# A change to a kernel

A Trainium2 kernel in raw Bass. Each change is traced through the code before it is run; then its result is given, and at the end why.

## The inputs

From the reference program:

~~~python
D_MODEL = 1024
BATCH = 1
SEQ = 512
DEPTH = 2
SSM_GROUP = 16
N_GROUPS = D_MODEL // SSM_GROUP
SSM_STATE = 64
N_HEADS = 16
HEAD_DIM = D_MODEL // N_HEADS
ATTN_DIM = N_HEADS * HEAD_DIM
D_FF = 4 * D_MODEL
Q_BLOCK = 128
N_A_LAYERS = DEPTH // 2
N_B_LAYERS = DEPTH - N_A_LAYERS
RMS_EPS = 1e-6
DT_MIN = 1e-3
DT_MAX = 1e-1
DEPTH_2 = 1
MEM_LEN = 256
DIFF_HEADS = 8
DIFF_HEAD_DIM = 64
DIFF_V_DIM = 2 * DIFF_HEAD_DIM
DIFF_QK_WIDTH = DIFF_HEADS * 2 * DIFF_HEAD_DIM
DIFF_WIDTH = DIFF_HEADS * DIFF_V_DIM
CONV_WIDTH = D_MODEL
CONV_K = 3
MEM_HEADS = 4
MEM_HEAD_DIM = 256
MEM_WIDTH = MEM_HEADS * MEM_HEAD_DIM
N_BRANCH = 3
D_FF_2 = 4 * D_MODEL
NORM_EPS = 1e-6
MASK_VALUE = -1e30
SPLIT_SIZES = (DIFF_QK_WIDTH, DIFF_QK_WIDTH, DIFF_WIDTH, 3 * CONV_WIDTH, MEM_WIDTH, N_BRANCH * D_MODEL)
SPLIT_POINTS = tuple(int(v) for v in np.cumsum(SPLIT_SIZES)[:-1])
PROJ_WIDTH = int(sum(SPLIT_SIZES))
_drawn_inputs = setup_inputs
def setup_inputs(seed=0):
    out = dict(first_inputs(seed))
    for name, value in second_inputs(seed + 1).items():
        if name != "x":
            out[name + "_2"] = value
    return out
def setup_inputs(seed=0):
    import zlib
    import numpy as np
    out = dict(_drawn_inputs(seed))
    spreads = {}
    factors = {'ssm_a_re': 64.0,
     'norm_mem_g_2': 8.0,
     'q_norm_g_2': 6.577,
     'k_norm_g_2': 6.163,
     'lam_k1_2': 2.997,
     'lam_q2_2': 24.141,
     'lam_k2_2': 64.0,
     'subln_g_2': 11.855,
     'mq_norm_g_2': 8.0,
     'mk_norm_g_2': 8.0,
     'norm_mlp_g_2': 3.802}
    for name, (base, spread) in spreads.items():
        noise = np.random.default_rng([zlib.crc32(name.encode()), seed]).standard_normal(out[name].shape)
        drawn = base * np.exp(spread * noise) if base else spread * noise
        out[name] = __import__('jax').numpy.asarray(drawn.astype(out[name].dtype))
    for name, factor in factors.items():
        out[name] = (out[name] * factor).astype(out[name].dtype)
    return out
~~~

## The kernel

This version passes the check below. Parts that the changes do not touch are left out, as marked.

~~~python
import math
from contextlib import ExitStack
import numpy as np
import concourse.bass as bass
from concourse import mybir
F32 = mybir.dt.float32
F32R = mybir.dt.float32r
ACT = mybir.ActivationFunctionType
ALU = mybir.AluOpType
AX = mybir.AxisListType
P = 128
D = 1024
L = 512
KC = D // P
TB = L // P
# ... lines 16 to 35 left out
STAGES = [("glu", 16)]
# ... lines 37 to 44 left out
FIRST, COUNT, NSLAB = {}, dict(STAGES), 0
for _n, _c in STAGES:
    FIRST[_n] = NSLAB
    NSLAB += _c
RAW = 4
MEM_SLABS, MEM_PAIRS, MEM_ROWS = 16, 8, 4
VECS = ["mlp0", "mix1", "kv", "mlp1", "final", "mix_2", "memg", "mlp_2", "cw0", "cw1", "cw2", "bg0", "bg1", "bg2"]
COLS = ["bf", "qg", "kg", "sub", "mq0", "mq1", "mk0", "mk1", "sgn"]
# ... lines 53 to 55 left out
class Slab:
    def __init__(self, at, idx, it, body):
        self.at, self.idx, self.it, self.body = at, idx, it, body
    def done(self, d=0):
        n = self.at + d + 1
        return n if self.it is None else self.it * self.body + n
    def raw_full(self, d=0):
        n = 16 * ((self.at + d) // RAW + 1)
        return n if self.it is None else self.it * (16 * self.body // RAW) + n
# ... lines 65 to 70 stand in the diff
    def up(self, sem, by=1):
        self.n[sem] = self.n.get(sem, 0) + by
        return self.now(sem)
    def now(self, sem, d=0):
        n = self.n.get(sem, 0) + d
        return n if self.it is None or not self.per.get(sem) else self.it * self.per[sem] + n
def loop(eng, cnt, times, per):
    before = {s: cnt.n.get(s, 0) for s in per}
    with eng.Fori(0, times) as it:
        cnt.it, cnt.per = it, per
        yield it
        cnt.it, cnt.per = None, {}
# ... lines 83 to 85 left out
def slabs(eng, cnt, name, per, body=4, peel=0):
    first, count = FIRST[name], COUNT[name]
# ... lines 88 to 99 left out
def two_blocks(nc, a):
    ctx = ExitStack()
    base = 16512
    KB = 1024
    def at(name, off, shape, dt=F32):
        return nc.alloc_sbuf_tensor_at(name, [P] + list(shape), dt, offset=base + off)
# ... lines 106 to 111 left out
    XH, XL = at("x_hi", P1 * KB, [KC, L], F32R), at("x_lo", (P1 + 16) * KB, [KC, L], F32R)
    AH, AL = at("a_hi", P2 * KB, [KC, L], F32R), at("a_lo", (P2 + 16) * KB, [KC, L], F32R)
    QH, QL = at("q_hi", P3 * KB, [KC, L], F32R), at("q_lo", (P3 + 16) * KB, [KC, L], F32R)
    KH, KL = at("k_hi", P4 * KB, [KC, L], F32R), at("k_lo", (P4 + 16) * KB, [KC, L], F32R)
    VH2, VL2 = at("v2_hi", P2 * KB, [TB, D], F32R), at("v2_lo", (P2 + 16) * KB, [TB, D], F32R)
    NE = TB * (TB + 1) // 2 * P
# ... lines 118 to 127 left out
    D_E = [at(f"dif_e{i}", (48 + 5 * i) * KB, [NE]) for i in range(2)]
# ... lines 129 to 145 left out
    S = ss("ssm_s", G * NK * 4, [G, NK])
# ... lines 147 to 181 left out
    RB = sm("rms", [L])
    T, T2, SQ, ACC, PSQ = (sm(n, [L]) for n in ("t", "t2", "sq", "acc", "psq"))
    VAL = at("val", (P2 + 28) * KB, [L])
    ident = sm("ident", [P])
    onesr, bo64 = sm("ones", [P], F32R), sm("ones64", [P], F32R)
# ... lines 187 to 193 stand in the diff
    vec = {n: VECT[:, i, :] for i, n in enumerate(VECS)}
    col = {n: COLT[:, i:i + 1] for i, n in enumerate(COLS)}
    lamv = at("lam_v", (P4 + 31) * KB, [4 * HD])
    mx, sums, rs = sm("mx", [2, TB]), sm("sums", [2, TB]), sm("rs", [2, TB])
    lam2, nlam, epsc = sm("lam2", [2]), sm("nlam", [1]), sm("epsc", [len(PERS) + 1])
    vec["final_mix"] = sm("final_mix", [KC])[:]
    MBUF = (T, VAL, at("val2", (P2 + 24) * KB, [L]), at("val3", (P2 + 30) * KB, [L]))
# ... lines 201 to 213 left out
    with ctx:
        LIN = [pb("lin0"), pb("lin1")]
# ... lines 216 to 219 left out
        TRP = ctx.enter_context(nc.psum_tensor("tr", [P, 2 * 512], F32))
        TR = [TRP[:, 0:512], TRP[:, 512:1024], pb("tr2")]
        AUX = TR[2]
# ... lines 223 to 237 left out
        s_used, s_evac = sem("slab_used"), sem("slab_evac")
        s_x, s_hid = sem("x_ready"), sem("hid_ready")
        s_t, s_h = sem("t_ready"), sem("h_ready")
# ... lines 241 to 243 left out
        s_ss, s_ms, s_v, s_rt = sem("sumsq_ready"), sem("meansq_ready"), sem("var_ready"), sem("root_ready")
        s_sig, s_sq, s_tp = sem("sig_ready"), sem("square_ready"), sem("transposed")
        s_const = sem("consts_ready")
        s_sqh = sem("square_hi")
# ... lines 248 to 251 left out
        s_ph, s_pl, s_o, s_oh = sem("probs_hi"), sem("probs_lo"), sem("attn_out"), sem("attn_hi")
# ... lines 253 to 279 left out
        def _(sp):
# ... lines 281 to 320 left out
            def z_load(h):
                sp.wait_ge(s_zd[h], 16 * CH)
                sp.dma_start(ZB[:, h * KC // ZP:(h + 1) * KC // ZP, :],
                             a["z"][h * D // ZP:(h + 1) * D // ZP].rearrange("(n p) t -> p n t", p=P)).then_inc(s_zb[h], 16)
# ... lines 325 to 340 left out
            def forget_rows(pair, par):
# ... lines 342 to 347 left out
                for r, (dst, src) in enumerate(((FQB, FPH), (FQB, FPL), (FKB, FNH), (FKB, FNL))):
                    sp.dma_start(dst[f + r:f + r + 1, par, :].bitcast(F32), src[h:h + 1, :].bitcast(F32)).then_inc(s_frow[par], 16)
            qkv0 = FIRST["fox_qkv"]
            first, last = (qkv0 + 6) // RAW * RAW, -(-(qkv0 + 30) // RAW) * RAW
# ... lines 352 to 367 left out
        def _(pe):
            c = Counts()
            def linear(sl, xh, xl, cols=L, mid=None, ready=None, mid_at=3):
                b = (sl.at) % 2
                pe.wait_ge(s_lo, sl.done())
                if sl.at >= 2:
                    pe.wait_ge(s_evac, sl.done(-2))
                out = LIN[b][:, 0:cols]
# ... lines 376 to 382 stand in the diff
                    nc.tensor.matmul(out, WH[:, b, w], xl[:, k, 0:cols], start=False, stop=False)
                    last = nc.tensor.matmul(out, WL[:, b, w], xh[:, k, 0:cols], start=False, stop=(k == KC - 1))
                last.then_inc(s_used, 1)
            def mean_square(cols=L, wait=True):
                pe.wait_ge(s_ss, c.up(s_ss))
                nc.tensor.matmul(AUX[:, 0:cols], onesd, ACC[:, 0:cols], start=True, stop=True).then_inc(s_ms, 1)
            def chunks(n=KC, per=1):
                x0 = c.now(s_x)
                c.up(s_x, n)
                return lambda k: x0 + per * (k + 1)
            def stage(name, xh, xl, cols=L, ready=None, norm=False, mid=None, mid_at=3):
                first = ready is not None
                second = None
                for sl in slabs(pe, c, name, {}, peel=int(first)):
# ... lines 397 to 401 left out
                    first = False
            mem_at = [0]
            def memory(n):
                for i in range(mem_at[0], mem_at[0] + n):
                    slab, k = divmod(i, KC)
                    pair, half = divmod(slab, 2)
                    bank = MB_OF[pair]
                    if k == 0:
                        pe.wait_ge(s_mw[slab % RAW], 16 * (slab // RAW + 1))
# ... lines 411 to 468 left out
            def within(b):
                pe.wait_ge(s_mt[b % 2], 16 * CH * (b // 2 + 1))
                if WB[b] in MB_OF:
                    pe.wait_ge(s_mread, max(p for p in range(MEM_PAIRS - 1) if MB_OF[p] is WB[b]) + 1)
# ... lines 473 to 505 left out
            def glu_part(sl, chunks_of):
# ... lines 507 to 513 left out
                if chunks_of[-1] == KC - 1:
                    last.then_inc(s_used, 1)
# ... lines 516 to 523 left out
            def mlp(name):
                ready = chunks()
                hid0 = c.now(s_hid)
                buf = [(AH, AL), (QH, QL)]
                for part in ("up0", "up1", "down0", "up2", "down1", "up3", "down2", "down3"):
                    q = int(part[-1])
                    if part[:-1] == "up":
                        stage(f"{name}.{part}", XH, XL, L, ready, True)
                        ready = None
# ... lines 533 to 537 left out
            def to_keys(name, xh, xl, cols=L, blocks=TB, first=None, behind=None):
                def turn(t, x_seen):
                    pe.wait_ge(s_x, x_seen)
                    for b in range(blocks):
                        last = nc.tensor.transpose(TR[0][:, b * P:(b + 1) * P], t[:, b * P:(b + 1) * P], ident[:])
                    last.then_inc(s_tp, 1)
                before = None
                for sl in slabs(pe, c, name, {s_x: 4}, peel=1):
# ... lines 546 to 552 stand in the diff
                    c.up(s_x)
                def last_turn():
                    pe.wait_ge(s_evac, FIRST[name] + COUNT[name])
                    turn(T2, c.now(s_x, -1))
                return last_turn
            stage("fox_f", AH, AL, L, chunks(2 * KC, 2))
# ... lines 559 to 580 left out
            def causal_values(out, vh, vl, ph, pl, cols):
                for kb in range(TB):
# ... lines 583 to 585 left out
                    dst = out[:, kb * P:L]
# ... lines 587 to 619 left out
            def fox_o_part(sl, chunks_of):
# ... lines 621 to 630 left out
                if chunks_of[-1] == KC - 1:
                    last.then_inc(s_used, 1)
# ... lines 633 to 669 left out
            for i in range(2, COUNT["fox_o"]):
                linear(Slab(FIRST["fox_o"] + i, i, None, 0), QH, QL)
            mlp("mlp2")
            def final_mean_squares():
                pe.wait_ge(s_xcomb, 1)
                nc.tensor.matmul(AUX[:], onesd, SQ[:], start=True, stop=True).then_inc(s_ms, 1)
                nc.tensor.matmul(TR[1][:], onesd, ACC[:], start=True, stop=True).then_inc(s_ms, 1)
            def square_sums(out, ones, hi, start=True, stop=True):
# ... lines 678 to 697 stand in the diff
                    for i, qb in enumerate(bank):
                        n, q = (qb + 1) * P, slice(qb * P, (qb + 1) * P)
                        nc.tensor.matmul(CS[qb], QH[rows, h, q], KH[rows, h, 0:n], start=(i == 0), stop=False)
                        nc.tensor.matmul(CS[qb], QH[rows, h, q], KL[rows, h, 0:n], start=False, stop=False)
                        nc.tensor.matmul(CS[qb], QL[rows, h, q], KH[rows, h, 0:n], start=False, stop=False)
# ... lines 703 to 705 left out
                    last.then_inc(s_sc, 1)
            dif_x0 = c.now(s_x)
            def first_scores():
                pe.wait_ge(s_x, dif_x0 + 2 * KC + 1)
                dif_scores(0, 0)
# ... lines 711 to 718 stand in the diff
                square_sums(AUX, onesr, HSQH)
            for h in range(DH):
                linear(Slab(FIRST["conv"] + 3 * h, 3 * h, None, 0), XH, XL, mid=head_mean_square if h else tail, mid_at=2 if h else 3)
                linear(Slab(FIRST["conv"] + 3 * h + 1, 3 * h + 1, None, 0), XH, XL)
                if h == 0:
                    pe.wait_ge(s_x, c.now(s_x))
                causal_transposes(D_E[0])
# ... lines 726 to 766 left out
            def mem_scores(h):
                for qb in range(TB):
                    q = slice(qb * P, (qb + 1) * P)
                    for j in range(2):
                        ch = 2 * h + j
                        nc.tensor.matmul(MS[qb], KH[:, ch, q], MKH[:, ch, :], start=(j == 0), stop=False)
                        nc.tensor.matmul(MS[qb], KH[:, ch, q], MKL[:, ch, :], start=False, stop=False)
                        last = nc.tensor.matmul(MS[qb], KL[:, ch, q], MKH[:, ch, :], start=False, stop=(j == 1))
# ... lines 775 to 787 stand in the diff
                if h + 1 < MH:
                    pe.wait_ge(s_x, mem_x0 + 2 * (h + 2))
                    mem_scores(h + 1)
                for qb in range(TB):
                    pe.wait_ge(s_p, c.up(s_p))
                    for kb in range(MB):
                        last = nc.tensor.transpose(TR[kb][:, qb * P:(qb + 1) * P], M_E[:, qb, kb * P:(kb + 1) * P], ident[:])
# ... lines 795 to 812 left out
        def _(act):
            c = Counts()
            def split_hi(sl):
                if sl.at + 2 >= NSLAB: return
                b, r = (sl.at + 2) % 2, (sl.at + 2) % RAW
                act.wait_ge(s_raw[r], sl.raw_full(2))
                if sl.at >= 0:
                    act.wait_ge(s_used, sl.done())
                nc.scalar.activation(WH[:, b, :], raw[:, r, :], ACT.Copy).then_inc(s_hi, 1)
            def f32(ap):
                return ap.bitcast(F32)
            def hi(dst, src, scale=1.0):
                nc.scalar.activation(dst, src, ACT.Copy, scale=scale).then_inc(s_h, 1)
            def root(y, ms, per=D, ready=s_ms):
                act.wait_ge(ready, c.up(ready))
                i = PERS.index(per) if per else len(PERS)
                nc.scalar.activation(y, ms, ACT.Abs_reciprocal_sqrt, bias=epsc[:, i:i + 1]).then_inc(s_rt, 1)
                c.up(s_rt)
            def root_and_half_square(y, ms, t, per):
                root(y, ms, per)
                act.wait_ge(s_rt, c.now(s_rt))
                nc.scalar.activation(t, y, ACT.Square, scale=0.5 ** 0.5).then_inc(s_rt, 1)
                c.up(s_rt)
            act.dma_start(T2[:, 0:5 * G], a["ssm_s"]).then_inc(s_in[0], 16)
# ... lines 837 to 840 left out
            for dst, name in ((Cre, "c_re"), (Cim, "c_im")):
                act.dma_start(dst[:], a[name]).then_inc(s_in[4], 16)
# ... lines 843 to 846 left out
            for h in range(2):
                g = slice(h * G // 2, (h + 1) * G // 2)
                nc.scalar.activation(USQ[:, g, :], U[:, g, :], ACT.Square).then_inc(s_usq, 1)
            def mem_read(p):
# ... lines 851 to 855 left out
                nc.scalar.activation(mem_stage[p], MB_OF[p][:], ACT.Copy).then_inc(s_mread, 1)
            top, bot = slice(0, NS), slice(NS, P)
            act.wait_ge(s_pow, 1)
            for first, x, y in ((0, XT, YT), (1, XTP, YTP)):
                if first:
                    act.wait_ge(s_in[2], 16)
                    act.wait_ge(s_me, 16)
                    for k in range(KC):
                        nc.scalar.activation(ME[:, k, :], ME[:, k, :], ACT.Copy, scale=vec["memg"][:, k:k + 1]).then_inc(s_mex, 1)
                j = slice(first, first + CH)
                nc.scalar.activation(x[top], LR[top, j, :], ACT.Copy).then_inc(s_xt, 1)
                nc.scalar.activation(x[bot], LI[bot, j, :], ACT.Copy).then_inc(s_xt, 1)
                nc.scalar.activation(y[top], LI[top, j, :], ACT.Copy, scale=-1.0).then_inc(s_xt, 1)
                nc.scalar.activation(y[bot], LR[bot, j, :], ACT.Copy).then_inc(s_xt, 1)
# ... lines 870 to 941 left out
            def mlp(name, next_gain, squares=False):
                buf = (AH, QH)
# ... lines 944 to 962 left out
            def keys(name, dst, blocks=TB, behind=None):
                for sl in slabs(act, c, name, {s_tp: 4}, peel=int(behind is not None)):
                    split_hi(sl)
                    if behind is not None and sl.idx == 0:
                        behind()
                    act.wait_ge(s_tp, c.up(s_tp))
                    hi(dst[:, 0:blocks, bass.ds(sl.chunk() * P, P)], TR[0][:, 0:blocks * P].rearrange("p (b d) -> p b d", b=blocks))
# ... lines 970 to 975 left out
            def fox_q_hi(j):
                act.wait_ge(s_evac, fox_slab(j).done())
                for par in range(2):
                    hi(FQB[HALF[par], par, :], T[HALF[par], :])
                    nc.scalar.activation(FQA[HALF[par], par, :], T[HALF[par], :], ACT.Copy).then_inc(s_dup, 1)
            def fox_k_hi(j):
                act.wait_ge(s_evac, fox_slab(j).done())
                for par in range(2):
                    hi(FKA[HALF[par], par, :], T[HALF[par], :])
                    nc.scalar.activation(FKA[HALF[1 - par], par, :], T[HALF[par], :], ACT.Copy).then_inc(s_dup, 1)
# ... lines 986 to 993 left out
            def causal_exps(E, comp=0):
                for bank in BANKS:
                    act.wait_ge(s_mx, c.up(s_mx))
                    for qb in bank:
                        nc.scalar.activation(E[:, E_OFF[qb]:E_OFF[qb] + (qb + 1) * P], CS[qb], ACT.Exp, bias=mx[:, comp, qb:qb + 1],
                                             accum_out=sums[:, comp, qb:qb + 1]).then_inc(s_e, 1)
            def causal_hi(dst):
                act.wait_ge(s_tp, c.up(s_tp))
                for bank, n in ((0, L), (1, L), (2, 2 * P)):
                    nc.scalar.activation(dst[:, bank * L:bank * L + n], TR[bank][:, 0:n], ACT.Copy).then_inc(s_ph, 1)
            FOLD = (SQ, PSQ)
            def fox_fold(par):
                act.wait_ge(s_o, c.up(s_o))
                nc.scalar.activation(FOLD[par][0:HD, :], TR[0][HD:P, :], ACT.Copy).then_inc(s_fold, 1)
            def fox_out(par, ch):
                act.wait_ge(s_sum, 2 * ch + par + 1)
                nc.scalar.activation(QH[HALF[par], ch, :], ACC[HALF[par], :], ACT.Copy).then_inc(s_oh, 1)
# ... lines 1011 to 1040 left out
            def residual_hi(name, g):
                for sl in slabs(act, c, name, {}):
                    split_hi(sl)
                    act.wait_ge(s_evac, sl.done())
                    hi(row(XH, sl.chunk()), row(R, sl.chunk()), gain(g, sl.chunk()))
            act.wait_ge(s_v, c.up(s_v))
            nc.scalar.activation(lam2[:], lam2[:], ACT.Exp).then_inc(s_rt, 1)
            c.up(s_rt)
            residual_hi("fox_o", "mlp1")
            act.wait_ge(s_gfm, 1)
            mlp("mlp2", (("final_mix", XH),), True)
# ... lines 1052 to 1082 stand in the diff
            for h in range(DH):
                conv = [Slab(FIRST["conv"] + 3 * h + i, 3 * h + i, None, 0) for i in range(3)]
                if h:
                    causal_exps(D_E[1], 1)
                    root_and_half_square(ACC[:], AUX[:], T2[:], 2 * HD)
                    dif_out(h - 1)
                split_hi(conv[0])
                split_hi(conv[1])
                causal_hi(D_PH)
                if h + 1 < DH:
                    causal_exps(D_E[0], 0)
                split_hi(conv[2])
# ... lines 1095 to 1103 stand in the diff
                if i == 0:
                    act.wait_ge(s_evac, FIRST["conv"] + COUNT["conv"])
                    act.wait_ge(s_o, c.now(s_o))
                    act.wait_ge(s_mst, 16 * MEM_PAIRS)
                    act.dma_start(MX[:], a["mem"]).then_inc(s_memin, 16)
# ... lines 1109 to 1114 left out
            def mixed(name, b):
                for sl in slabs(act, c, name, {s_mg: 2}, peel=1):
                    split_hi(sl)
                    if sl.idx % 2 == 0:
                        act.wait_ge(s_evac, sl.done())
                        nc.scalar.activation(SQ[:], T[:], ACT.Sigmoid, bias=gain(b, sl.chunk(2))).then_inc(s_sig, 1)
# ... lines 1121 to 1130 left out
            def conv_out():
                act.wait_ge(s_krt, 1)
                for sl in slabs(act, c, "conv_o", {s_mg: 2, s_kt: 1, s_km: 1, s_kn: 1}):
                    split_hi(sl)
                    h = sl.chunk(4)
                    if sl.idx % 2 == 0:
                        act.wait_ge(s_evac, sl.done())
                        nc.scalar.activation(SQ[:], T[:], ACT.Sigmoid, bias=gain("bg1", sl.chunk(2))).then_inc(s_sig, 1)
                    else:
                        c.up(s_mg)
                    if sl.idx % 4 == 0:
                        act.wait_ge(s_kt, c.up(s_kt))
                        nc.scalar.activation(KSQ[:], heads(KR, h), ACT.Square).then_inc(s_ksq, 1)
                    if sl.idx % 4 == 1:
                        for mb in range(MB):
                            v = bass.ds(h * 2 * P, 2 * P) if not isinstance(h, int) else slice(2 * h * P, 2 * (h + 1) * P)
                            nc.scalar.activation(MVH[:, mb, v], VR[:, mb, v], ACT.Copy, scale=KEYR[:, mb:mb + 1]).then_inc(s_vhi, 1)
                    if sl.idx % 4 == 2:
                        act.wait_ge(s_km, c.up(s_km))
                        nc.scalar.activation(KACC[:], AUX[:, 0:ML], ACT.Abs_reciprocal_sqrt, bias=epsc[:, 1:2]).then_inc(s_kroot, 1)
                    if sl.idx % 4 == 3:
                        act.wait_ge(s_kn, c.up(s_kn))
                        nc.scalar.activation(heads(MKH, h), heads(KR, h), ACT.Copy).then_inc(s_khi, 1)
            conv_out()
            def mem_exps():
                for qb in range(TB):
                    if qb % 2 == 0:
# ... lines 1158 to 1164 stand in the diff
                for kb in range(MB):
                    nc.scalar.activation(M_PH[:, kb, :], TR[kb][:], ACT.Copy).then_inc(s_ph, 1)
                if h + 1 < MH:
                    mem_exps()
                split_hi(Slab(FIRST["mem_g"] + 2 * h + 1, 2 * h + 1, None, 0))
                for j in range(2):
                    act.wait_ge(s_o, c.up(s_o))
                    nc.scalar.activation(KH[:, 2 * h + j, :], MO[j][:], ACT.Copy).then_inc(s_oh, 1)
            act.wait_ge(s_evac, FIRST["mem_g"] + COUNT["mem_g"])
# ... lines 1174 to 1182 left out
        def _(dve):
            c = Counts()
            TT, STT, TS = nc.vector.tensor_tensor, nc.vector.scalar_tensor_tensor, nc.vector.tensor_scalar
# ... lines 1186 to 1190 left out
            def split_lo(sl):
                if sl.at + 2 >= NSLAB: return
                b, r = (sl.at + 2) % 2, (sl.at + 2) % RAW
                dve.wait_ge(s_hi, sl.done(2))
                TT(WL[:, b, :], raw[:, r, :], f32(WH[:, b, :]), ALU.subtract).then_inc(s_lo, 1)
            def lo(dst, src, h, ready, scale=1.0):
                dve.wait_ge(s_h, c.up(s_h))
                STT(out=dst, in0=src, scalar=scale, in1=f32(h), op0=ALU.mult, op1=ALU.subtract).then_inc(ready, 1)
                c.up(ready)
# ... lines 1200 to 1204 left out
            def split_read():
                dve.wait_ge(s_x, c.now(s_x))
# ... lines 1207 to 1213 left out
            def minus_inv_rms(y, ms, cols, per):
                t = T2[:, 0:cols]
                dve.wait_ge(s_rt, c.up(s_rt, 2))
                after(STT(out=t, in0=ms, scalar=EPS * per / D, in1=t, op0=ALU.add, op1=ALU.mult))
                after(STT(out=y, in0=t, scalar=-1.5, in1=y, op0=ALU.add, op1=ALU.mult))
# ... lines 1219 to 1363 left out
            def mlp(name, next_gain):
                hid = ((AH, AL), (QH, QL))
                for part in ("up0", "up1", "down0", "up2", "down1", "up3", "down2", "down3"):
# ... lines 1367 to 1369 left out
                    for sl in slabs(dve, c, f"{name}.{part}", {s_t: 4, s_h: 4, s_hid: 4} if up else {s_h: 4 * len(next_gain), s_x: 4 * len(next_gain)} if last else {}, peel=int(part == "up0")):
                        dve.wait_ge(s_used, sl.done())
                        n = sl.chunk()
                        if up:
                            first = part == "up0" and sl.idx == 0
# ... lines 1375 to 1395 left out
            def keys(name, rb, h, l, cols=L, blocks=TB, behind=None):
                for sl in slabs(dve, c, name, {s_h: 4, s_x: 4}, peel=int(behind is not None)):
                    dve.wait_ge(s_used, sl.done())
                    TT((T, T2)[sl.idx % 2][:, 0:cols], LIN[sl.at % 2][:, 0:cols], rb, ALU.mult).then_inc(s_evac, 1)
                    split_lo(sl)
                    if behind is not None and sl.idx == 0:
                        behind()
                    s = bass.ds(sl.chunk() * P, P)
                    lo(l[:, 0:blocks, s], TR[0][:, 0:cols].rearrange("p (b d) -> p b d", b=blocks), h[:, 0:blocks, s], s_x)
# ... lines 1405 to 1453 left out
            def causal_max(comp=0):
# ... lines 1455 to 1459 left out
            def causal_lo(h, l):
                for bank, n in ((0, L), (1, L), (2, 2 * P)):
                    dve.wait_ge(s_ph, c.up(s_ph))
                    s = slice(bank * L, bank * L + n)
                    TT(l[:, s], TR[bank][:, 0:n], f32(h[:, s]), ALU.subtract).then_inc(s_pl, 1)
# ... lines 1465 to 1471 left out
            def fox_sum(par):
                dve.wait_ge(s_fold, c.up(s_fold))
                dve.wait_ge(s_x, c.now(s_x))
                TT(ACC[HALF[par], :], TR[0][0:HD, :], FOLD[par][0:HD, :], ALU.add).then_inc(s_sum, 1)
            def fox_out(par, ch):
                dve.wait_ge(s_oh, c.up(s_oh))
                TT(QL[HALF[par], ch, :], ACC[HALF[par], :], f32(QH[HALF[par], ch, :]), ALU.subtract).then_inc(s_x, 1)
# ... lines 1479 to 1511 left out
            def residual(name, g):
                for sl in slabs(dve, c, name, {s_h: 4, s_x: 4}):
                    n = sl.chunk()
                    dve.wait_ge(s_used, sl.done())
                    TT(row(R, n), row(R, n), LIN[sl.at % 2][:], ALU.add).then_inc(s_evac, 1)
# ... lines 1517 to 1538 left out
            dve.wait_ge(s_gfm, 1)
            mlp("mlp2", (("final_mix", XH, XL),))
            dve.wait_ge(s_xsum, 1)
            STT(out=SQ[:], in0=ACC[:], scalar=EPS, in1=PSQ[:], op0=ALU.mult, op1=ALU.add).then_inc(s_xcomb, 1)
            split_lo(Slab(FIRST["dif_q"], 0, None, 0))
            inv_root(RB[:], AUX[:], T2[:], EPS * EPS)
# ... lines 1545 to 1579 stand in the diff
                refine(PSQ[:], TR[1][:], ACC[:], EPS)
            keys("dif_v", RB[:], VH2, VL2, behind=behind_first_values)
            def dif_probs():
                dve.wait_ge(s_e, c.up(s_e, 2 * TB))
                after(nc.vector.reciprocal(rs[:], sums[:]))
                after(TS(rs[:, 1, :], rs[:, 1, :], nlam[:], None, ALU.mult))
# ... lines 1586 to 1590 left out
            def dif_norm():
                minus_inv_rms(ACC[:], AUX[:], L, 2 * HD)
                dve.wait_ge(s_oh, c.up(s_oh))
                STT(out=T[:], in0=T[:], scalar=col["sub"], in1=ACC[:], op0=ALU.mult, op1=ALU.mult).then_inc(s_t, 1)
# ... lines 1595 to 1597 left out
            for h in range(DH):
# ... lines 1599 to 1604 left out
                dve.wait_ge(s_used, conv[0].done())
                TT(u, LIN[conv[0].at % 2][:], RB[:], ALU.mult).then_inc(s_evac, 1)
# ... lines 1607 to 1609 left out
                dve.wait_ge(s_used, conv[1].done())
                dve.wait_ge(s_evac, conv[0].done())
                TT(u, LIN[conv[1].at % 2][:], u, ALU.mult).then_inc(s_evac, 1)
# ... lines 1613 to 1621 left out
                dve.wait_ge(s_used, conv[2].done())
                TT(y, LIN[conv[2].at % 2][:], y, ALU.mult).then_inc(s_evac, 1)
                split_lo(conv[2])
                dve.wait_ge(s_evac, conv[2].done())
                TT(y, y, RB[:], ALU.mult).then_inc(s_t, 1)
# ... lines 1627 to 1630 left out
            def mixed(name, first=False):
                per = {s_sig: 2, s_mg: 2}
                for sl in slabs(dve, c, name, per):
                    dve.wait_ge(s_used, sl.done())
                    if sl.idx % 2 == 0:
                        split_read()
                        TT(T[:], LIN[sl.at % 2][:], RB[:], ALU.mult).then_inc(s_evac, 1)
# ... lines 1638 to 1641 left out
                    if first:
                        TT(row(M, n), LIN[sl.at % 2][:], SQ[:], ALU.mult).then_inc(s_evac, 1)
# ... lines 1644 to 1647 left out
                    TT(T2[:], LIN[sl.at % 2][:], SQ[:], ALU.mult).then_inc(s_evac, 1)
                    split_lo(sl)
                    dve.wait_ge(s_evac, sl.done())
                    TT(row(M, n), row(M, n), T2[:], ALU.add).then_inc(s_mg, 1)
# ... lines 1652 to 1660 left out
            def conv_out():
                for sl in slabs(dve, c, "conv_o", {s_sig: 2, s_mg: 2, s_kroot: 1, s_khi: 1, s_vhi: 2, s_step: 3}):
                    dve.wait_ge(s_used, sl.done())
                    h, n = sl.chunk(4), sl.chunk(2)
                    if sl.idx % 2 == 0:
                        split_read()
                        TT(T[:], LIN[sl.at % 2][:], RB[:], ALU.mult).then_inc(s_evac, 1)
                    else:
                        dve.wait_ge(s_sig, c.up(s_sig))
                        TT(T2[:], LIN[sl.at % 2][:], SQ[:], ALU.mult).then_inc(s_evac, 1)
                    split_lo(sl)
                    if sl.idx % 2:
                        dve.wait_ge(s_evac, sl.done())
                        TT(row(M, n), row(M, n), T2[:], ALU.add).then_inc(s_mg, 1)
# ... lines 1675 to 1677 left out
                    if sl.idx % 4 == 1:
                        for mb in range(MB):
                            v = bass.ds(h * 2 * P, 2 * P) if not isinstance(h, int) else slice(2 * h * P, 2 * (h + 1) * P)
                            dve.wait_ge(s_vhi, c.up(s_vhi))
                            STT(out=MVL[:, mb, v], in0=VR[:, mb, v], scalar=KEYR[:, mb:mb + 1], in1=f32(MVH[:, mb, v]),
                                op0=ALU.mult, op1=ALU.subtract).then_inc(s_mkv, 1)
# ... lines 1684 to 1692 left out
                    if sl.idx % 4 == 3:
                        dve.wait_ge(s_khi, c.up(s_khi))
                        TT(heads(MKL, h), heads(KR, h), f32(heads(MKH, h)), ALU.subtract).then_inc(s_mkv, 2)
            conv_out()
            def mem_max():
# ... lines 1698 to 1703 left out
            def mem_gate(i):
                sl = Slab(FIRST["mem_g"] + i, i, None, 0)
                dve.wait_ge(s_used, sl.done())
                TT(MG[i][:], LIN[sl.at % 2][:], RB[:], ALU.mult).then_inc(s_evac, 1)
                split_lo(sl)
            def mem_probs():
                dve.wait_ge(s_e, c.up(s_e, TB))
# ... lines 1711 to 1717 stand in the diff
                mem_gate(2 * h)
                if h + 1 < MH:
                    mem_max()
                for kb in range(MB):
                    dve.wait_ge(s_ph, c.up(s_ph))
                    i = TT(M_PL[:, kb, :], TR[kb][:], f32(M_PH[:, kb, :]), ALU.subtract)
                i.then_inc(s_pl, 1)
                mem_gate(2 * h + 1)
                for j in range(2):
                    dve.wait_ge(s_oh, c.up(s_oh))
                    TT(KL[:, 2 * h + j, :], MO[j][:], f32(KH[:, 2 * h + j, :]), ALU.subtract).then_inc(s_x, 1)
                    c.up(s_x)
            for n in range(KC):
                sl = Slab(FIRST["mem_o"] + n, n, None, 0)
                dve.wait_ge(s_used, sl.done())
# ... lines 1733 to 1735 left out
                TT(T2[:], LIN[sl.at % 2][:], MG[n][:], ALU.mult).then_inc(s_evac, 1)
                split_lo(sl)
                dve.wait_ge(s_evac, sl.done())
                TT(M[:, n, :], M[:, n, :], T2[:], ALU.add).then_inc(s_mg, 1)
# ... lines 1740 to 1746 left out
        def _(pool):
            c = Counts()
            g_ = nc.gpsimd
# ... lines 1750 to 1783 left out
            def lag_zero(b):
                pool.wait_ge(s_kp, 2 * (b + 1))
                lag0 = KP[0:GC, b % 2, :, CH - 1, :]
                g_.tensor_tensor(lag0, lag0, DK[0:GC, b * GB:(b + 1) * GB, :], ALU.add).then_inc(s_kd, 1)
# ... lines 1788 to 1790 left out
            for b in range(BATCHES):
# ... lines 1792 to 1802 left out
                g_.tensor_tensor(clb, clb, TC[:], ALU.add).then_inc(s_cl, 1)
# ... lines 1804 to 1811 left out
            for n in range(KC):
                pool.wait_ge(s_t, c.up(s_t))
                square_sum(R[:, n, :], n)
            pool.sem_inc(s_ss, 1)
            def residual_squares(stage):
                for n in range(KC):
                    pool.wait_ge(s_evac, FIRST[stage] + n + 1)
# ... lines 1819 to 1822 left out
            for par in range(2):
                for t in (FQB, FKB):
                    after(g_.memset(t[FROW[par]:FROW[par] + 4, par, :].bitcast(F32), 1.0))
            pool.sem_inc(s_pad, 1)
            residual_squares("mlp1.down3")
            residual_squares("fox_o")
            for n in range(1, KC):
                pool.wait_ge(s_xq, 2 * (n + 1))
                for total, squares in ((PSQ, XQG), (ACC, XQ)):
                    after(g_.tensor_tensor(total[:], squares[:, 0, :] if n == 1 else total[:], squares[:, n, :], ALU.add))
# ... lines 1833 to 1840 stand in the diff
            pool.wait_ge(s_memin, 16)
            for n in range(KC):
                square_sum(MX[:, n, :], n, ML, MSQ)
            pool.sem_inc(s_ss, 1)
            for n in range(COUNT["mem_q"]):
                square_lo(SQH)
            residual_squares("merge_o")
TWO_PI = (6.28125, float(np.float32(0.0019350051879882812)), float(np.float32(2 * math.pi - 6.28125 - 0.0019350051879882812)))
def kernel(**inputs):
# ... lines 1850 to 1858 left out
        up, down = cols(w1), [cols(w2[q * D:(q + 1) * D]) for q in range(QUARTERS)]
# ... lines 1860 to 1883 left out
    def col(v):
# ... lines 1885 to 1919 left out
~~~

## The check

Each version is built for the chip and then run in the instruction-level simulator with its race detector on. The run must end, and the outputs must be finite and agree with the reference within bounds. A version can fail by a data race, a semaphore race, a deadlock, NaN or inf, wrong values, a read of memory that it has not written, or a refusal by the build. The simulator fills memory that was never written with NaN and refuses most reads of bytes that still belong to an earlier tile.

## Change 1, to the kernel above

~~~diff
--- before.py
+++ after.py
@@ -65,6 +65,9 @@
     def chunk(self, per=1):
         n = self.idx // per
         return n if self.it is None else self.it * (self.body // per) + n
+QK = 16
+def mean_at(i):
+    return max(KC * (i + 1) + KC - 1, 2 * KC + KC - 1 + 7 * i)
 class Counts:
     def __init__(self):
         self.n, self.it, self.per = {}, None, {}
@@ -187,7 +190,7 @@
     onesd = onesr[:].bitcast(F32)
     ones_build = RB[:, P:3 * P].rearrange("p (i n) -> p i n", i=2)
     bo16 = PSQ[:, 0:P]
-    SQL = at("sq_lo", 198 * KB, [L], F32R)[:]
+    SQL = at("sq_lo", 198 * KB, [L], F32R)
     SQH, HSQH = at("sq_hi", (P2 + 4) * KB, [L], F32R), at("head_sq_hi", 58 * KB, [L], F32R)
     maskr, identr = sm("mask_r", [P], F32R), sm("ident_r", [P], F32R)
     VECT, COLT = sm("vecs", [len(VECS), KC]), sm("cols", [len(COLS)])
@@ -376,7 +379,10 @@
                 for k in range(KC):
                     if ready is not None:
                         pe.wait_ge(s_x, ready(k))
-                    if k == mid_at and mid is not None:
+                    if isinstance(mid, dict):
+                        if k in mid:
+                            mid[k]()
+                    elif k == mid_at and mid is not None:
                         mid()
                     w = slice(k * P, (k + 1) * P)
                     nc.tensor.matmul(out, WH[:, b, w], xh[:, k, 0:cols], start=(k == 0), stop=False)
@@ -546,7 +552,7 @@
                     def mid():
                         pe.wait_ge(s_evac, sl.done(-1))
                         turn((T, T2)[(sl.idx + 1) % 2], c.now(s_x, -1))
-                    linear(sl, xh, xl, cols, mid if before else first, mid_at=3 if before else 5)
+                    linear(sl, xh, xl, cols, mid if before else first)
                     if behind is not None and before is None:
                         behind()
                     before = sl
@@ -678,20 +684,26 @@
                 pe.wait_ge(s_sqh, c.up(s_sqh, 2))
                 nc.tensor.matmul(out[:], ones[:], hi[:], start=start, stop=False)
                 pe.wait_ge(s_sq, c.up(s_sq))
-                nc.tensor.matmul(out[:], ones[:], SQL, start=False, stop=stop).then_inc(s_ms, 1)
-            def head_norm(name, ones, xh, xl, group=1, ready=None, first=None, before_last=None):
-                def means(i):
-                    out = AUX if i != 1 or ready is None else TR[0]
-                    square_sums(out, ones, SQH, i % group == 0, i % group == group - 1)
-                for i in range(COUNT[name]):
-                    late = i == 1 and ready is not None
-                    mid = first if i == 0 else final_mean_squares if late else (lambda: means(i - 1))
-                    if before_last is not None and i == COUNT[name] - 1:
+                nc.tensor.matmul(out[:], ones[:], SQL[:], start=False, stop=stop).then_inc(s_ms, 1)
+            def qk_mean(i):
+                return lambda: square_sums((AUX, TR[0])[i % 2], bo64, SQH)
+            def query_keys(ready, before_last):
+                for n in range(QK):
+                    mids = {mean_at(i) % KC: qk_mean(i) for i in range(QK) if mean_at(i) // KC == n}
+                    if n == 1:
+                        mids[3] = final_mean_squares
+                    if n == QK - 1:
                         before_last()
-                    linear(Slab(FIRST[name] + i, i, None, 0), xh, xl, mid=mid, ready=None if i else ready, mid_at=3 if late else 5)
-                    if late:
-                        means(0)
-                return lambda: means(COUNT[name] - 1)
+                    linear(Slab(FIRST["dif_q"] + n, n, None, 0), XH, XL, mid=mids, ready=None if n else ready)
+                return {mean_at(QK - 1) % KC: qk_mean(QK - 1)}
+            def mem_queries(before_last):
+                def mean(i):
+                    return {KC - 1: lambda: square_sums((TR[0], AUX)[i // 2 % 2], onesr, SQH, i % 2 == 0, i % 2 == 1)}
+                for n in range(KC):
+                    if n == KC - 1:
+                        before_last()
+                    linear(Slab(FIRST["mem_q"] + n, n, None, 0), XH, XL, mid=mean(n - 1) if n else None)
+                return mean(KC - 1)
             def dif_scores(h, comp):
                 rows = slice(HD * comp, HD * comp + HD)
                 for bank in BANKS:
@@ -711,8 +723,7 @@
             def second_scores():
                 pe.wait_ge(s_e, c.up(s_e, TB))
                 dif_scores(0, 1)
-            tail = head_norm("dif_q", bo64, XH, XL, ready=chunks())
-            tail = head_norm("dif_k", bo64, XH, XL, first=tail, before_last=first_scores)
+            tail = query_keys(chunks(), first_scores)
             c.up(s_x, 2 * KC)
             tail = to_keys("dif_v", XH, XL, first=tail, behind=second_scores)
             def head_mean_square():
@@ -775,13 +786,13 @@
                     if qb % 2:
                         last.then_inc(s_sc, 1)
             def mem_gate(i, mid=None):
-                linear(Slab(FIRST["mem_g"] + i, i, None, 0), XH, XL, mid=mid, mid_at=5)
+                linear(Slab(FIRST["mem_g"] + i, i, None, 0), XH, XL, mid=mid)
             mem_x0 = c.now(s_x)
             def first_mem_scores():
                 pe.wait_ge(s_x, mem_x0 + 2)
                 pe.wait_ge(s_mkv, 4 * MH)
                 mem_scores(0)
-            tail = head_norm("mem_q", onesr, XH, XL, 2, before_last=first_mem_scores)
+            tail = mem_queries(first_mem_scores)
             for h in range(MH):
                 mem_gate(2 * h, tail if h == 0 else None)
                 pe.wait_ge(s_e, c.up(s_e, TB))
@@ -1052,31 +1063,53 @@
             split_hi(Slab(FIRST["dif_q"], 0, None, 0))
             root(RB[:], AUX[:], None)
             root(PSQ[:], TR[1][:])
-            def head_norm(name, dst, bufs, cols=L, group=1, per=D, before_last=None, pair_first=False):
-                def his(first):
-                    for i in range(first, first + group):
+            def squares(src):
+                nc.scalar.activation(SQH[:], src[:], ACT.Square).then_inc(s_sqh, 1)
+                nc.scalar.activation(SQ[:], src[:], ACT.Square).then_inc(s_sqh, 1)
+            def qk_root(i):
+                root_and_half_square(ACC[:], (AUX, TR[0])[i % 2][:], T2[:], D)
+            def qk_hi(i):
+                act.wait_ge(s_t, c.up(s_t))
+                hi((QH if i < KC else KH)[:, i % KC, :], MBUF[i % 4][:])
+            def query_keys(before_last):
+                for n in range(1, QK):
+                    if n == QK - 1:
+                        before_last()
+                    means = [i for i in range(QK) if mean_at(i) // KC == n]
+                    for i in means:
+                        qk_root(i)
+                        if i == means[-1]:
+                            split_hi(Slab(FIRST["dif_q"] + n, n, None, 0))
+                        act.wait_ge(s_evac, FIRST["dif_q"] + i + 2)
+                        squares(MBUF[(i + 1) % 4])
+                        qk_hi(i)
+                    if n == 1:
+                        split_hi(Slab(FIRST["dif_q"] + n, n, None, 0))
+                        act.wait_ge(s_evac, FIRST["dif_q"] + 1)
+                        squares(MBUF[0])
+                qk_root(QK - 1)
+                qk_hi(QK - 1)
+            query_keys(lambda: causal_exps(D_E[0], 0))
+            keys("dif_v", VH2, behind=lambda: causal_exps(D_E[1], 1))
+            def mem_queries(before_last):
+                def group_his(g):
+                    for i in range(2 * g, 2 * g + 2):
                         act.wait_ge(s_t, c.up(s_t))
-                        hi(dst[:, i, :], bufs[i % len(bufs)][:, 0:cols])
-                for i in range(COUNT[name]):
-                    sl = Slab(FIRST[name] + i, i, None, 0)
-                    if before_last is not None and i == COUNT[name] - 1:
+                        hi(KH[:, i, :], MBUF[i % 4][:])
+                for n in range(KC):
+                    if n == KC - 1:
                         before_last()
-                    act.wait_ge(s_evac, sl.done())
-                    nc.scalar.activation(SQH[:], bufs[i % len(bufs)][:], ACT.Square).then_inc(s_sqh, 1)
-                    nc.scalar.activation(SQ[:], bufs[i % len(bufs)][:], ACT.Square).then_inc(s_sqh, 1)
-                    if i and i % group == 0:
-                        his(i - group)
-                    if sl.at != FIRST["dif_q"]:
-                        split_hi(sl)
-                    if i % group == group - 1:
-                        ms = TR[0] if pair_first and i == 1 else AUX
-                        root_and_half_square(ACC[:, 0:cols], ms[:, 0:cols], T2[:, 0:cols], per)
-                    else:
+                    if n % 2:
                         act.wait_ge(s_ms, c.up(s_ms))
-                his(COUNT[name] - group)
-            head_norm("dif_q", QH, (T, VAL), pair_first=True)
-            head_norm("dif_k", KH, (T, VAL), before_last=lambda: causal_exps(D_E[0], 0))
-            keys("dif_v", VH2, behind=lambda: causal_exps(D_E[1], 1))
+                    elif n:
+                        root_and_half_square(ACC[:], (TR[0], AUX)[(n // 2 - 1) % 2][:], T2[:], 2 * P)
+                    split_hi(Slab(FIRST["mem_q"] + n, n, None, 0))
+                    act.wait_ge(s_evac, FIRST["mem_q"] + n + 1)
+                    squares(MBUF[n % 4])
+                    if n and n % 2 == 0:
+                        group_his(n // 2 - 1)
+                root_and_half_square(ACC[:], AUX[:], T2[:], 2 * P)
+                group_his(KC // 2 - 1)
             def dif_out(n):
                 act.wait_ge(s_t, c.up(s_t))
                 hi(QH[:, n, :], T[:])
@@ -1095,9 +1128,9 @@
                 act.wait_ge(s_t, c.up(s_t))
                 hi(KH[:, h, :], CY[:, h, :])
                 act.wait_ge(s_o, c.up(s_o))
+                nc.scalar.activation(T[:], TR[0][:], ACT.Copy).then_inc(s_oh, 1)
                 nc.scalar.activation(HSQH[:], TR[0][:], ACT.Square).then_inc(s_sqh, 1)
                 nc.scalar.activation(SQ[:], TR[0][:], ACT.Square).then_inc(s_sqh, 1)
-                nc.scalar.activation(T[:], TR[0][:], ACT.Copy).then_inc(s_oh, 1)
             root_and_half_square(ACC[:], AUX[:], T2[:], 2 * HD)
             dif_out(DH - 1)
             def memory_in(i):
@@ -1158,7 +1191,7 @@
                         act.wait_ge(s_mx, c.up(s_mx))
                     nc.scalar.activation(M_E[:, qb, :], MS[qb], ACT.Exp,
                                          bias=mx[:, 0, qb:qb + 1], accum_out=sums[:, 0, qb:qb + 1]).then_inc(s_e, 1)
-            head_norm("mem_q", KH, MBUF, L, 2, 2 * P, mem_exps)
+            mem_queries(mem_exps)
             for h in range(MH):
                 split_hi(Slab(FIRST["mem_g"] + 2 * h, 2 * h, None, 0))
                 act.wait_ge(s_tp, c.up(s_tp))
@@ -1545,35 +1578,40 @@
             resid_root = c.up(s_rt)
             def norm_resid(n):
                 STT(out=R[:, n, :], in0=R[:, n, :], scalar=gain("final", n), in1=PSQ[:], op0=ALU.mult, op1=ALU.mult).then_inc(s_rnorm, 1)
-            def head_norm(name, rb, gs, h, l, bufs, cols=L, group=1, per=D, before_last=None, in_last=None, pair_first=False):
-                def los(first):
-                    for i in range(first, first + group):
-                        lo(l[:, i, :], bufs[i % len(bufs)][:, 0:cols], h[:, i, :], s_x)
-                for i in range(COUNT[name]):
-                    sl = Slab(FIRST[name] + i, i, None, 0)
-                    if before_last is not None and i == COUNT[name] - 1:
+            def query_evac(slab, buf):
+                dve.wait_ge(s_used, slab + 1)
+                split_read()
+                TT(buf[:], LIN[slab % 2][:], RB[:], ALU.mult).then_inc(s_evac, 1)
+            def query_norm(ms, bufs, gains, per, slab):
+                minus_inv_rms(ACC[:], ms[:], L, per)
+                dve.wait_ge(s_evac, slab + 1)
+                for b, g in zip(bufs, gains):
+                    STT(out=b[:], in0=b[:], scalar=col[g], in1=ACC[:], op0=ALU.mult, op1=ALU.mult).then_inc(s_t, 1)
+                    c.up(s_t)
+            def query_keys(before_last):
+                first = FIRST["dif_q"]
+                def qk_norm(i):
+                    query_norm((AUX, TR[0])[i % 2], [MBUF[i % 4]], ["qg" if i < KC else "kg"], D, first + i)
+                def qk_lo(i):
+                    h, l = (QH, QL) if i < KC else (KH, KL)
+                    lo(l[:, i % KC, :], MBUF[i % 4][:], h[:, i % KC, :], s_x)
+                for n in range(1, QK):
+                    if n == QK - 1:
                         before_last()
-                    for n in range(2 * i if pair_first and i < 2 else i, 2 if pair_first and i == 0 else i + 1):
-                        dve.wait_ge(s_used, FIRST[name] + n + 1)
-                        split_read()
-                        TT(bufs[n % len(bufs)][:, 0:cols], LIN[(FIRST[name] + n) % 2][:, 0:cols], rb, ALU.mult).then_inc(s_evac, 1)
-                    if i and i % group == 0:
-                        los(i - group)
-                    if sl.at != FIRST["dif_q"]:
-                        split_lo(sl)
-                    if i % group < group - 1:
-                        continue
-                    if in_last is not None and i == COUNT[name] - 1:
-                        in_last()
-                    minus_inv_rms(ACC[:, 0:cols], (TR[0] if pair_first and i == 1 else AUX)[:, 0:cols], cols, per)
-                    dve.wait_ge(s_evac, sl.done())
-                    for j in range(group):
-                        s = bufs[(i - group + 1 + j) % len(bufs)][:, 0:cols]
-                        STT(out=s, in0=s, scalar=col[gs[j]], in1=ACC[:, 0:cols], op0=ALU.mult, op1=ALU.mult).then_inc(s_t, 1)
-                        c.up(s_t)
-                los(COUNT[name] - group)
-            head_norm("dif_q", RB[:], ["qg"], QH, QL, (T, VAL), pair_first=True)
-            head_norm("dif_k", RB[:], ["kg"], KH, KL, (T, VAL), before_last=causal_max)
+                    if n == 1:
+                        query_evac(first, MBUF[0])
+                    query_evac(first + n, MBUF[n % 4])
+                    means = [i for i in range(QK) if mean_at(i) // KC == n]
+                    for i in means:
+                        qk_norm(i)
+                        if i == means[0]:
+                            split_lo(Slab(first + n, n, None, 0))
+                        qk_lo(i)
+                    if n == 1:
+                        split_lo(Slab(first + n, n, None, 0))
+                qk_norm(QK - 1)
+                qk_lo(QK - 1)
+            query_keys(causal_max)
             def behind_first_values():
                 causal_max(1)
                 dve.wait_ge(s_rt, resid_root)
@@ -1711,7 +1749,26 @@
                 after(nc.vector.reciprocal(rs[:, 0, :], sums[:, 0, :]))
                 for qb in range(TB):
                     TS(M_E[:, qb, :], M_E[:, qb, :], rs[:, 0, qb:qb + 1], None, ALU.mult).then_inc(s_p, 1)
-            head_norm("mem_q", RB[:], ["mq0", "mq1"], KH, KL, MBUF, L, 2, 2 * P, mem_max, mem_probs)
+            def mem_queries(before_last, after_last):
+                first = FIRST["mem_q"]
+                def group_norm(g):
+                    query_norm((TR[0], AUX)[g % 2], [MBUF[2 * g % 4], MBUF[2 * g % 4 + 1]], ["mq0", "mq1"], 2 * P, first + 2 * g + 1)
+                def group_los(g):
+                    for i in range(2 * g, 2 * g + 2):
+                        lo(KL[:, i, :], MBUF[i % 4][:], KH[:, i, :], s_x)
+                for n in range(KC):
+                    if n == KC - 1:
+                        before_last()
+                    query_evac(first + n, MBUF[n % 4])
+                    if n and n % 2 == 0:
+                        group_norm(n // 2 - 1)
+                    split_lo(Slab(first + n, n, None, 0))
+                    if n and n % 2 == 0:
+                        group_los(n // 2 - 1)
+                after_last()
+                group_norm(KC // 2 - 1)
+                group_los(KC // 2 - 1)
+            mem_queries(mem_max, mem_probs)
             for h in range(MH):
                 if h:
                     mem_probs()
@@ -1833,8 +1890,8 @@
             pool.sem_inc(s_xsum, 1)
             def square_lo(hi):
                 pool.wait_ge(s_sqh, c.up(s_sqh, 2))
-                g_.tensor_tensor(SQL, SQ[:], hi[:].bitcast(F32), ALU.subtract).then_inc(s_sq, 1)
-            for n in range(COUNT["dif_q"] + COUNT["dif_k"]):
+                g_.tensor_tensor(SQL[:], SQ[:], hi[:].bitcast(F32), ALU.subtract).then_inc(s_sq, 1)
+            for n in range(QK):
                 square_lo(SQH)
             for h in range(DH):
                 square_lo(HSQH)
~~~

### Trace

1. The diff, in order:
- `QK = 16` and `mean_at(i)` place mean i at a slab and chunk.
- `SQL` becomes a tensor; its uses become `SQL[:]`.
- `linear` accepts a dict of `mid` calls.
- `to_keys` drops `mid_at=5`.
- PE `head_norm` becomes `query_keys` (banks `AUX`, `TR[0]`) and `mem_queries` (`TR[0]`, `AUX`).
- `mem_gate` drops `mid_at=5`.
- ACT gets `squares`, `qk_root`, `qk_hi` and `mem_queries`.
- In the difference heads, the copy into `T` moves ahead of the two squares.
- DVE gets `query_evac`, `query_norm`, `query_keys` and `mem_queries`; the q/k stages now use four `MBUF` buffers.
- Pool loops `QK` times.

2. `mean_at(i) = max(8i+15, 7i+23)`. Values: i=0 gives 23 (slab 2, k7); 1 gives 30 (3, k6); 2 gives 37 (4, k5); 5 gives 58 (7, k2); 6 gives 65 (8, k1); 7 gives 72 (9, k0); 8 gives 79 (9, k7); 9 gives 87 (10, k7); 14 gives 127 (15, k7); 15 gives 135 (16, k7).
Slab 9 holds two means with distinct keys. Slab 16 is `dif_v` slab 0, and the returned dict uses key 7 there. Slab 1 has only `mids[3]`. Lambdas bind i through the argument of `qk_mean`. Every mean is issued once.

3. Do ACT and DVE match these trips? Both use `mean_at(i) // KC == n` for n = 1..15, covering i = 0..14, then handle 15. `s_ms` gets two increments from `final_mean_squares`, taken by `root(RB[:]...)` and `root(PSQ[:]...)`, then one per mean, taken by `qk_root`. `s_sqh` gets 2 per item: item 0 at n=1 and item i+1 beside mean i up to i=14, so 16 items. Pool runs `range(QK)`, also 16. The counts agree.

4. First trips. PE slab 1 stops at k3 for `s_xcomb`, then finishes. DVE makes `RB`, evacuates slab 0 into `MBUF[0]`, slab 1 into `MBUF[1]`, then runs `split_lo(1)`. ACT does `split_hi(1)`, waits `FIRST+1` and squares `MBUF[0]`. PE slab 2 waits evac 0 and the split made before the stage; mean 0 at k7 meets its squares. ACT trip 2: root 0, `split_hi(2)`, wait `FIRST+2` (evac of slab 1, already done), squares 1, then `qk_hi(0)` on `s_t`. DVE trip 2: evac 2, norm 0, `split_lo(2)`, lo 0. No cycle.

5. Trip 9: could DVE's `split_lo(9)`, taken at `means[0]`, wait for ACT's `split_hi(9)`, taken at `means[-1]`, while ACT waits for DVE?
- ACT: root 7; wait `FIRST+9` (evac of slab 8, from trip 8); squares 8; `qk_hi(7)`.
- PE can then run mean 8 at k7 and finish slab 9.
- DVE: evac 9, norm 7 with its `s_t`, then waits in `split_lo(9)`.
- ACT: `qk_hi(7)` passes, root 8 passes, `split_hi(9)` has `s_used`, and DVE is released.
- ACT squares 9 (`FIRST+10` done) and waits `s_t` of 8; DVE does lo 7, norm 8, lo 8.
The suspected cycle does not form.

6. Last trips. PE's `first_scores` before slab 15 waits `dif_x0 + 17`: 8 chunks plus 9 los, so item 8, `KL` head 0, is included; it came in trip 9. `causal_max` precedes evac 15 on DVE, and `causal_exps` precedes root 14 on ACT; squares 14 was done in trip 14, so PE finishes slab 15. Squares 15 waits `FIRST+16`, evac 15. Mean 15 runs in slab 16, whose split came from trip 14. Root 15 and norm 15 follow. Each slab 1..15 is split exactly once.

7. Are the single `SQH`, `SQ`, `SQL`, `ACC` and `T2` overwritten early? `squares(MBUF[(i+1) % 4])` follows `qk_root(i)`, which waited `s_ms` of mean i; PE had waited Pool's `s_sq`. `qk_root(i+1)` follows `qk_hi(i)`, whose `s_t` comes from the STT reading `ACC`. Squares 0 comes after both final roots, so `SQ` and `ACC` are no longer needed by `final_mean_squares`. Closed.

8. Banks. Mean i+2 reuses mean i's bank. It needs squares i+2, issued after `qk_hi(i)`, hence after DVE's `minus_inv_rms`. Mean 0 in `AUX` follows evac 0, hence the `RB` work. Mean 15 is in `TR[0]`, where `to_keys` transposes: the turn in slab 17 waits `c.now(s_x, -1)` = `dif_x0+24`, which includes lo 15. The Trainium skill says two engines on one bank and quadrant at once raise an error; these waits prevent that. The map of `CS` is left out, but `causal_hi` reads `TR` in the loop beside `causal_exps`, and the `TR[0]` turn runs behind live scores, so disjointness is indicated.

9. `MBUF` reuse. Evac n overwrites item n-4. Trip 8 overwrites item 4, finished in trip 6; trip 9 overwrites item 5, finished in trip 7; trip 13 overwrites item 9, finished in trip 10. `split_read` also waits all los, and a lo follows ACT's hi and squares.
`val2` and `val3` sit at P2+24 and P2+30, inside `VL2` (P2+16 to P2+32). Keys' first `VL2` write follows lo 15 on DVE and waits keys' first hi, itself after hi 15. `SQH` (P2+4) lies under `VH2` row 1; ACT's first write there waits `s_tp` of a PE turn issued after mean 15. `XQ`/`XQG` placement is unseen, but evac follows `s_xsum`, where Pool has finished with them. Some other tenants of P2+24 are in omitted declarations.

10. `mem_queries`. Mean n-1 runs at slab n, k7; pairs go `TR[0]`, `AUX`, `TR[0]`, `AUX`, with start on even and stop on odd. ACT takes `s_ms` at n = 1..7 and once after: 8 for 8 means. Roots at n=2,4,6 read `TR[0]`, `AUX`, `TR[0]`, and the last reads `AUX`; DVE's `(TR[0], AUX)[g % 2]` agrees. Mean 4 into `TR[0]` needs squares 4, after `group_his(0)`. Evac 4 over item 0 follows `group_los(0)` at n=2.
`mem_max` at n=7 needs `mem_x0+2`, met at n=2. After slab `mem_g` 0, transposes into `TR[0]` wait `s_p`; DVE's group 2 norm at n=6 precedes `mem_probs`, and ACT's root at n=6 precedes `mem_exps`. Group 3 is in `AUX`. Closed.

11. Does the moved copy into `T` lose an order? Nothing waited between the three activations, so it moves only past two same-engine reads of `TR[0]`. It now precedes the squares whose `s_sqh` the PE mean waits on; the Trainium skill describes ScalarE's queue as strict FIFO. The `s_oh` count is unchanged. DVE's in-place work on `T` still waits roots of the mean and `s_oh`.

12. Operands: `SQL[:]` is an AP of the same bytes for Pool in SBUF and for the matmul. `query_norm` reads at most one PSUM tensor per instruction. The `dif_v` call of `to_keys` passes the dict, so its mean runs at k7 and not at the default k3. No buffer is added.

13. Weighing: no fault was met. The riskiest new access is mean 15 in `TR[0]`, with `val3` under `VL2`; it is closed by `turn((T, T2)[(sl.idx + 1) % 2], c.now(s_x, -1))`. Residual risk lies in the omitted memory map of P2+24 to P2+32. The version should pass.

Verdict before the run: it passes the check (chance of passing: 87 in 100).

### Result

The version passed the check. It also gave the right result on a Trainium2 chip.

## Why change 1 passed

A near version failed with a data race:

~~~text
PsumBankConflict: PSUM bank conflict (core 0): PE WRITE(tr) and the earlier Activation READ(tr) both use PSUM bank 5, partitions 0-31, and nothing orders them: the earlier instruction is Activation instruction #1040 and engine PE is only synchronized with Activation instructions through #1039.
Prior Instruction I-12457 : ACT Activation wait:S[meansq_ready]>=38 out=[dt.float32@acc_135_set:[[512, 128], [1, 512]]] in=[dt.float32@tr_set:[[1024, 128], [1, 512]], dt.float32@epsc_154_set+1:[[4, 128], [1, 1]], 1, 0] func=ActivationFunctionType.Abs_reciprocal_sqrt  update:S[root_ready]++1
[cut]
~~~

From that version to this one:

~~~diff
--- before.py
+++ after.py
@@ -699,5 +699,5 @@
             def mem_queries(before_last):
                 def mean(i):
-                    return {KC - 1: lambda: square_sums((AUX, TR[0])[i // 2 % 2], onesr, SQH, i % 2 == 0, i % 2 == 1)}
+                    return {KC - 1: lambda: square_sums((TR[0], AUX)[i // 2 % 2], onesr, SQH, i % 2 == 0, i % 2 == 1)}
                 for n in range(KC):
                     if n == KC - 1:
@@ -1103,5 +1103,5 @@
                         act.wait_ge(s_ms, c.up(s_ms))
                     elif n:
-                        root_and_half_square(ACC[:], (AUX, TR[0])[(n // 2 - 1) % 2][:], T2[:], 2 * P)
+                        root_and_half_square(ACC[:], (TR[0], AUX)[(n // 2 - 1) % 2][:], T2[:], 2 * P)
                     split_hi(Slab(FIRST["mem_q"] + n, n, None, 0))
                     act.wait_ge(s_evac, FIRST["mem_q"] + n + 1)
@@ -1109,5 +1109,5 @@
                     if n and n % 2 == 0:
                         group_his(n // 2 - 1)
-                root_and_half_square(ACC[:], TR[0][:], T2[:], 2 * P)
+                root_and_half_square(ACC[:], AUX[:], T2[:], 2 * P)
                 group_his(KC // 2 - 1)
             def dif_out(n):
@@ -1753,5 +1753,5 @@
                 first = FIRST["mem_q"]
                 def group_norm(g):
-                    query_norm((AUX, TR[0])[g % 2], [MBUF[2 * g % 4], MBUF[2 * g % 4 + 1]], ["mq0", "mq1"], 2 * P, first + 2 * g + 1)
+                    query_norm((TR[0], AUX)[g % 2], [MBUF[2 * g % 4], MBUF[2 * g % 4 + 1]], ["mq0", "mq1"], 2 * P, first + 2 * g + 1)
                 def group_los(g):
                     for i in range(2 * g, 2 * g + 2):
~~~

The place where this could most easily break is the last group mean of `mem_queries`. DVE runs `after_last()`, which is `mem_probs`, before `group_norm(KC // 2 - 1)`, so it raises `s_p` before it waits for the last root. PE then waits for `s_p` and transposes into `TR[kb]`, and `TR[0]` is among them. Nothing in that wait covers ACT's last root.

The near version put group 3 in `TR[0]`, with `root_and_half_square(ACC[:], TR[0][:], T2[:], 2 * P)`. Its message names an `Abs_reciprocal_sqrt` reading `tr` as #1040, with PE synchronized only through #1039. #1039 is likely the last `squares`, which PE waits for through `s_sqh` and which the printed loop issues just before that root. The PE write is likely the `M_E` transpose; the printed part of the message does not name it.

Here `(TR[0], AUX)[i // 2 % 2]` puts group 3 in `AUX`, and `TR[0]` ends with group 2. ACT's root of group 2 at `n == 6` precedes squares 6 and 7, whose `s_sqh` PE takes. DVE's `group_norm(2)` precedes `mem_probs`, hence `s_p`.

The deciding order is in the code. The rule that two engines may not use one PSUM bank and quadrant at once is in the message and the Trainium skill's PSUM page.

The trace in hindsight. The forecast was right. Step 10 decided it: it set ACT's root at `n == 6` before `mem_exps` and DVE's group 2 norm before `mem_probs`, and placed group 3 in `AUX`; the near version had group 3 in `TR[0]` and raced there. Recounted: `mean_at` gives 79 for item 8 and 135 for item 15; `mem_queries` takes `s_ms` eight times; the turn waits for 24 increments, 8 chunks and 16 los.

Step 13 ranked mean 15 first, although step 10's bank was the tighter place. Steps 8 and 9 rested on left-out lines for the map of `CS`, for `XQ` and for other tenants of P2+24; step 10 did not follow `AUX` to its next writer. The pass settles these doubts for the simulator, and the chip's right result was reported separately.

To carry over. When alternating PSUM banks are given to a pipeline of means, check which bank the last mean leaves under read, and whether the wait of that bank's next writer covers both ACT's root and DVE's read of it.
